# A change to a kernel

A Trainium2 kernel in Tile. Each change is traced through the code before it is run; then its result is given, and at the end why.

## The inputs

From the reference program:

~~~python
D_MODEL = 1024
BATCH = 1
SEQ = 1024
DEPTH = 1
GRID_W = 64
CTX_LEN = 256
EPS = 1e-6
CONV_W = 4
N_BRANCH = 3
S5_WIDTH = D_MODEL // 2
S5_GROUP = 16
S5_GROUPS = S5_WIDTH // S5_GROUP
S5_STATE = 64
M2_HEAD_DIM = 64
M2_INNER = D_MODEL
M2_HEADS = M2_INNER // M2_HEAD_DIM
M2_GROUPS = 4
M2_HPG = M2_HEADS // M2_GROUPS
M2_STATE = 64
M2_CHUNK = 128
M2_CONV_DIM = M2_INNER + 2 * M2_GROUPS * M2_STATE
LRU_WIDTH = D_MODEL // 2
LRU_BLOCKS = 8
LRU_BLOCK = LRU_WIDTH // LRU_BLOCKS
LRU_C = 8.0
N_EXPERTS = 16
CAPACITY = 2
D_EXPERT = D_MODEL
D_IN = S5_WIDTH + M2_INNER + M2_CONV_DIM + 2 * M2_HEADS + 2 * LRU_WIDTH + N_BRANCH * D_MODEL
kernel_name = 'hybrid_s5_ssd_rglru_ecmoe_diffusion'
~~~

The reference program's inputs, by name, type and shape:

~~~text
x: float32 [1, 1024, 1024]
c: float32 [1, 1024]
ctx: float32 [1, 256, 1024]
c_ctx: float32 [1024]
w_mod: float32 [1, 1024, 6144]
b_mod: float32 [1, 6144]
norm1_g: float32 [1, 1024]
norm2_g: float32 [1, 1024]
w_in: float32 [1, 1024, 7200]
s5_lam_re: float32 [1, 2, 32, 64]
s5_lam_im: float32 [1, 2, 32, 64]
s5_log_step: float32 [1, 2, 32]
s5_b_re: float32 [1, 2, 32, 64, 16]
s5_b_im: float32 [1, 2, 32, 64, 16]
s5_c_re: float32 [1, 2, 32, 16, 64]
s5_c_im: float32 [1, 2, 32, 16, 64]
s5_d: float32 [1, 512]
s5_w_glu: float32 [1, 512, 2048]
m2_conv_w: float32 [1, 4, 1536]
m2_conv_b: float32 [1, 1536]
m2_dt_bias: float32 [1, 2, 16]
m2_a_log: float32 [1, 2, 16]
m2_d: float32 [1, 16]
m2_norm_g: float32 [1, 1024]
m2_w_out: float32 [1, 1024, 1024]
lru_conv_w: float32 [1, 4, 512]
lru_conv_b: float32 [1, 512]
lru_w_a: float32 [1, 2, 8, 64, 64]
lru_b_a: float32 [1, 2, 512]
lru_w_x: float32 [1, 2, 8, 64, 64]
lru_b_x: float32 [1, 2, 512]
lru_lam: float32 [1, 2, 512]
lru_w_out: float32 [1, 512, 1024]
w_o: float32 [1, 1024, 1024]
moe_w_router: float32 [1, 1024, 16]
moe_w1: float32 [1, 16, 1024, 1024]
moe_w3: float32 [1, 16, 1024, 1024]
moe_w2: float32 [1, 16, 1024, 1024]
final_norm_g: float32 [1024]
~~~

## The kernel

This version passes the check below. Parts that the changes do not touch are left out, as marked.

~~~python
import math
from contextlib import ExitStack
import concourse.bass as bass
import concourse.tile as tile
from concourse import mybir
from concourse._compat import with_exitstack
F32 = mybir.dt.float32
F32R = mybir.dt.float32r
U32 = mybir.dt.uint32
I32 = mybir.dt.int32
AF = mybir.ActivationFunctionType
ALU = mybir.AluOpType
AX = mybir.AxisListType
PSUM = bass.MemoryType.PSUM
DRAM = bass.MemoryType.DRAM
P = 128
D = 1024
KC = 8
S = 1024
SC = 256
ST = S + SC
# ... lines 22 to 31 left out
OFF_U, OFF_Z, OFF_XBC, OFF_DT, OFF_XL, OFF_GL, OFF_G = 0, 512, 1536, 3072, 3104, 3616, 4128
def dap(t, off, dims):
    return bass.AP(tensor=t.tensor, offset=t.offset + off, ap=[list(d) for d in dims])
@with_exitstack
def backbone(ctx: ExitStack, tc: tile.TileContext, I, out, dbg=None, stop=None):
    nc = tc.nc
    V, A, G, T, Y = nc.vector, nc.scalar, nc.gpsimd, nc.tensor, nc.sync
    def emit(name, t, dt=F32):
        if dbg is None:
            return
        shape = tuple(t.shape)
        o = nc.dram_tensor("dbg_" + name, shape, dt, kind="ExternalOutput").ap()
        Y.dma_start(o, t)
        dbg.append("dbg_" + name)
    cp = ctx.enter_context(tc.tile_pool(name="const", bufs=1))
    dr = ctx.enter_context(tc.tile_pool(name="dram", bufs=1, space=DRAM))
# ... lines 48 to 52 left out
    def bank(name):
        return bankh[0](name)
    def pbank(name):
        return psp.tile([P, 512], F32, tag="pp", name=name, bufs=3)
    ident = cp.tile([P, P], F32, name="ident")
    jp = cp.tile([P, P], F32, name="jp")
    G.iota(jp, pattern=[[1, P]], base=0, channel_multiplier=-1, allow_small_or_imprecise_dtypes=True)
    V.tensor_scalar(ident, jp, 0.0, None, op0=ALU.is_equal)
    mle = cp.tile([P, P], F32, name="mle")
    V.tensor_scalar(mle, jp, 0.0, None, op0=ALU.is_ge)
    mge = cp.tile([P, P], F32, name="mge")
    V.tensor_scalar(mge, jp, 0.0, None, op0=ALU.is_le)
# ... lines 65 to 77 left out
    ccols = cp.tile([P, 64], F32, name="ccols")
    with tc.tile_pool(name="pq", bufs=1, reuse_waits="tile") as pq:
# ... lines 80 to 83 left out
        for nm, src, n in (("b_mod", I["b_mod"], 48), ("n1g", I["norm1_g"], 8), ("m2g", I["m2_norm_g"], 8),
                           ("m2cb", I["m2_conv_b"], 12), ("lcb", I["lru_conv_b"], 4),                            ("lba", I["lru_b_a"], 8), ("lbx", I["lru_b_x"], 8), ("llam", I["lru_lam"], 8)):
            Y.dma_start(prow[at:at + n, :], dap(src, 0, [[P, n], [1, P]]))
# ... lines 87 to 89 left out
        Y.dma_start(crow[0:48, :], dap(I["m2_conv_w"], 0, [[P, 48], [1, P]]))
        Y.dma_start(crow[48:64, :], dap(I["lru_conv_w"], 0, [[P, 16], [1, P]]))
        pb = bank("pb_par")
        T.transpose(pb[:, 0:P], prow, ident)
        T.transpose(pb[:, P:P + 64], crow, ident[:64, :64])
        V.tensor_copy(pcols, pb[:, 0:P])
        V.tensor_copy(ccols, pb[:, P:P + 64])
    def pc(nm, k):
        return pcols[:, PC[nm] + k:PC[nm] + k + 1]
    with tc.tile_pool(name="p0", bufs=1, reuse_waits="tile") as p0:
        craw = p0.tile([P, KC, 2], F32, name="craw")
        Y.dma_start(craw[:, :, 0], dap(I["c"], 0, [[KC, P], [1, KC]]))
        Y.dma_start(craw[:, :, 1], dap(I["c_ctx"], 0, [[KC, P], [1, KC]]))
        scc = cp.tile([P, KC, 2], F32, name="scc")
        A.activation(scc, craw, AF.Silu)
        ss = p0.tile([P, 10], F32, name="ss")
# ... lines 106 to 112 stand in the diff
            jk = p0.tile([P, D], mybir.dt.bfloat16, tag="jk", name=f"jk{i}", bufs=1)
            A.activation(jk, xt, AF.Square, accum_out=ss[:, i:i + 1])
            v = p0.tile([P, 4], F32, tag="v", name=f"v{i}", bufs=3)
            V.tensor_scalar(v[:, 0:1], ss[:, i:i + 1], 1.0 / D, EPS, op0=ALU.mult, op1=ALU.add)
            A.activation(v[:, 1:2], v[:, 0:1], AF.Sqrt)
# ... lines 118 to 120 left out
            V.tensor_scalar(v[:, 3:4], v[:, 3:4], -0.5, 1.5, op0=ALU.mult, op1=ALU.add)
            V.tensor_mul(v[:, 2:3], v[:, 2:3], v[:, 3:4])
            V.tensor_scalar(xt, xt, v[:, 2:3], None, op0=ALU.mult)
            for h in range(2):
                tb = bank(f"xtb{i}_{h}")
                for q in range(4):
                    T.transpose(tb[:, q * P:(q + 1) * P], xt[:, (4 * h + q) * P:(4 * h + q + 1) * P], ident)
                for q in range(4):
                    k = 4 * h + q
                    dst = xhT[k][:, i * P:(i + 1) * P]
                    if q % 2 == 0:
                        A.copy(dst, tb[:, q * P:(q + 1) * P])
# ... lines 133 to 164 left out
    def load_w(src, ld, col, m, nk, nm):
        with tc.high_priority(offset=WPRI):
            raw = wp.tile([P, nk, m], F32, tag="raw", name="raw_" + nm, bufs=3)
            Y.dma_start(raw, dap(src, col, [[ld, P], [P * ld, nk], [1, m]]))
# ... lines 169 to 173 left out
    def mm3(ps, wh, wl, xh, xl, nk, first=True, last=True):
        for k in range(nk):
            T.matmul(ps, wh(k), xh(k), start=(first and k == 0), stop=False)
            T.matmul(ps, wh(k), xl(k), start=False, stop=False)
            T.matmul(ps, wl(k), xh(k), start=False, stop=(last and k == nk - 1))
    def proj(col, m, joint, nm, evac):
        hi, lo = load_w(I["w_in"], 7200, col, m, KC, nm)
        chunks = [(0, 512, hxh, hxl, 0), (512, 512, hxh, hxl, 512)]
        if joint:
            chunks.append((1024, 256, hch, hcl, 0))
        for (t0, n, xh, xl, s0) in chunks:
            ps = pbank(f"pj_{nm}_{t0}")
            mm3(ps[:m, :n], lambda k: hi[:, k, :], lambda k: lo[:, k, :], lambda k: xh[:, k, s0:s0 + n], lambda k: xl[:, k, s0:s0 + n], KC)
# ... lines 187 to 199 stand in the diff
        NT = 19
        lam = p1.tile([P, 2, 32], F32, name="lam")
        pl = bank("pl")
        for e, nm in enumerate(("s5_lam_re", "s5_lam_im")):
            ln = p1.tile([32, 2, 64], F32, tag="ln", name=f"ln{e}", bufs=2)
            Y.dma_start(ln, dap(I[nm], 0, [[64, 32], [2048, 2], [1, 64]]))
            T.transpose(pl[:, e * 32:(e + 1) * 32], ln.rearrange("g d p -> g (d p)"), ident[:32, :32])
        V.tensor_copy(lam, pl[:, 0:64].rearrange("p (e g) -> p e g", e=2))
        step = p1.tile([P, 32], F32, name="step")
        for d in range(2):
            Y.dma_start(step[64 * d:64 * d + 64, :], dap(I["s5_log_step"], 32 * d, [[0, 64], [1, 32]]))
        A.activation(step, step, AF.Exp)
        arai = p1.tile([P, 2, 32], F32, name="arai")
        V.tensor_mul(arai, lam, step[:, None, :].to_broadcast([P, 2, 32]))
        a8 = p1.tile([P, 2, 32], F32, name="a8")
        V.tensor_scalar(a8, arai, 8.0, None, op0=ALU.mult)
        nA = p1.tile([P, NT], F32, name="nA")
        io = lambda t, st, n, b: G.iota(t, pattern=[[st, n]], base=b, channel_multiplier=0, allow_small_or_imprecise_dtypes=True)
# ... lines 218 to 225 stand in the diff
        io(nJ[0:64, 0:32], -1, 32, 31)
        io(nJ[64:128, 0:32], 1, 32, 0)
        io(nJ[0:64, 32:160], 1, 128, 0)
        io(nJ[64:128, 32:160], -1, 128, 127)
        pidx = p1.tile([64, 4], F32, name="pidx")
        G.iota(pidx[:, 0:1], pattern=[[1, 1]], base=0, channel_multiplier=1, allow_small_or_imprecise_dtypes=True)
        par = p1.tile([64, 2], F32, name="par")
        for q, b in enumerate((16.0, 32.0, 48.0)):
# ... lines 234 to 236 left out
        V.tensor_scalar(par[:, 0:1], par[:, 1:2], -1.0, 1.0, op0=ALU.mult, op1=ALU.add)
        eye16 = p1.tile([64, 16], F32, name="eye16")
        V.reduce_sum(eye16, ident[0:64, 0:64].rearrange("p (g o) -> p o g", o=16), axis=AX.X)
        d16 = p1.tile([64, 8], F32, name="d16")
        Y.dma_start(d16, dap(I["s5_d"], 0, [[1, 64], [64, 8]]))
        def sincos(ang, tmp, co, si):
            V.tensor_scalar(tmp, ang, INV_2PI, MAGIC, op0=ALU.mult, op1=ALU.add)
            V.tensor_scalar(tmp, tmp, MAGIC, None, op0=ALU.subtract)
            V.scalar_tensor_tensor(ang, tmp, -RC1, ang, op0=ALU.mult, op1=ALU.add)
            V.scalar_tensor_tensor(ang, tmp, -RC2, ang, op0=ALU.mult, op1=ALU.add)
            V.tensor_scalar(ang, ang, -math.pi, math.pi, op0=ALU.max, op1=ALU.min)
            A.activation(si, ang, AF.Sin)
            A.activation(tmp, ang, AF.Sin, scale=0.5)
            A.activation(tmp, tmp, AF.Square)
            V.tensor_scalar(co, tmp, -2.0, 1.0, op0=ALU.mult, op1=ALU.add)
        pw = p1.tile([P, 2, 32, NT], F32, name="pw")
# ... lines 253 to 259 stand in the diff
            nb = nA[:, None, :].to_broadcast(shp)
            V.tensor_mul(ang, arai[:, 1, :, None].to_broadcast(shp), nb)
            V.tensor_mul(mag, arai[:, 0, :, None].to_broadcast(shp), nb)
            A.activation(mag, mag, AF.Exp)
            sincos(ang, tmp, pw[:, 0], pw[:, 1])
            V.tensor_mul(pw[:, 0], pw[:, 0], mag)
            V.tensor_mul(pw[:, 1], pw[:, 1], mag)
            den = q4("den", 256).rearrange("p (a g) -> p a g", a=8)
# ... lines 268 to 283 left out
            Bn = [q4(f"Bn{e}", 512).rearrange("p (g i) -> p g i", i=16) for e in range(2)]
            for e, nm in enumerate(("s5_b_re", "s5_b_im")):
                for d in range(2):
                    Y.dma_start(Bn[e][64 * d:64 * d + 64], dap(I[nm], 32768 * d, [[16, 64], [1024, 32], [1, 16]]))
# ... lines 288 to 298 left out
            for e, nm in enumerate(("s5_c_re", "s5_c_im")):
                cb_ = bank(f"cb{e}")
                for b in range(4):
                    ct_ = p1.tile([P, 2, 64], F32, tag="ln", name=f"cld{e}{b}", bufs=2)
                    Y.dma_start(ct_, dap(I[nm], b * P * 64, [[64, P], [32768, 2], [1, 64]]))
# ... lines 304 to 311 stand in the diff
                if t0 < S:
                    h = t0 // 512
                    A.copy(u[:, :, 32 + h:160:2], ps.rearrange("p (t w) -> p t w", w=64))
# ... lines 315 to 321 stand in the diff
            ctile, half = divmod(hb, 2)
            g0 = 4 * hb
            gsl = slice(g0, g0 + 4)
            t5 = lambda nm, n=640: p1.tile([P, n], F32, tag="tt", name=f"{nm}{hb}", bufs=4)
            sh3 = [P, 4, 160]
            ang = t5("ra").rearrange("p (g c) -> p g c", g=4)
            tmp = t5("rt").rearrange("p (g c) -> p g c", g=4)
            co = p1.tile(sh3, F32, tag="co", name=f"co{hb}", bufs=S5B["co"])
            si = p1.tile(sh3, F32, tag="si", name=f"si{hb}", bufs=S5B["si"])
            V.tensor_mul(ang, a8[:, 1, gsl, None].to_broadcast(sh3), nJ[:, None, :].to_broadcast(sh3))
            sincos(ang, tmp, co, si)
            mc = p1.tile([P, 4, 32], F32, tag="mc", name=f"mc{hb}", bufs=1)
            V.tensor_mul(mc, a8[:, 0, gsl, None].to_broadcast([P, 4, 32]), nJ[:, None, 0:32].to_broadcast([P, 4, 32]))
            A.activation(mc, mc, AF.Exp)
            V.tensor_mul(co[:, :, 0:32], co[:, :, 0:32], mc)
            V.tensor_mul(si[:, :, 0:32], si[:, :, 0:32], mc)
            rho = p1.tile([P, 4, P], F32, tag="rho", name=f"rho{hb}", bufs=S5B["rho"])
            r8 = p1.tile([P, 4], F32, tag="r8", name=f"r8{hb}", bufs=2)
            A.activation(r8, a8[:, 0, gsl], AF.Exp)
# ... lines 341 to 375 left out
            G.tensor_mul(vg(tg), c_i, gr)
            G.tensor_add(Gt[:, 1], Gt[:, 1], tg)
            kf = bank(f"kf{hb}")
            kb = bank(f"kb{hb}")
            for jj in range(2):
                for e in range(2):
                    g = 2 * jj + e
                    lh = lambda h, q: cB[h, 2 * q, g0 + 2 * jj:g0 + 2 * jj + 2, :].rearrange("p g i -> p (g i)")
                    r = slice(32 * jj, 32 * jj + 32)
                    for q in range(2):
                        T.matmul(kf[r, e * 128:e * 128 + 128], lh(slice(0, 64), q), Gt[0:64, q, g, 0:128], start=(q == 0), stop=(q == 1))
                        T.matmul(kb[r, e * 144:e * 144 + 144], lh(slice(64, 128), q), Gt[64:128, q, g, :], start=(q == 0), stop=(q == 1))
            rsb = p1.tile([64, 240], F32, tag="rsb", name=f"rsb{hb}", bufs=2)
            for e in range(2):
                for o, src in ((slice(0, 112), kb[0:64, e * 144 + 32:e * 144 + 144]), (slice(112, 240), kf[0:64, e * 128:e * 128 + 128]),
                               (slice(112, 128), kb[0:64, e * 144:e * 144 + 16])):
                    if e == 0 and o.stop != 128:
                        V.tensor_scalar(rsb[:, o], src, par[:, 0:1], None, op0=ALU.mult)
                    else:
                        V.scalar_tensor_tensor(rsb[:, o], src, par[:, e:e + 1], rsb[:, o], op0=ALU.mult, op1=ALU.add)
# ... lines 396 to 413 stand in the diff
                    T.matmul(cx[:, e, g, :], Pm[:, e, g, :], U[:, g * 160:g * 160 + 32], start=True, stop=True)
            fin = p1.tile([P, 2, 4], F32, tag="fin", name=f"fin{hb}", bufs=2)
            ta = p1.tile([P, 2, 4, 32], F32, tag="ta", name=f"ta{hb}", bufs=1)
            wr, wi = co[:, :, 0:32], si[:, :, 0:32]
# ... lines 418 to 426 left out
            for e in range(2):
                vp = bank(f"vp{hb}_{e}").rearrange("p (g c) -> p g c", g=4)
                for g in range(4):
                    T.matmul(vp[0:64, g, :], Pm[:, e, g, 0:64], U[:, g * 160 + 31:g * 160 + 159], start=True, stop=True)
                    T.matmul(vp[64:128, g, :], Pm[:, e, g, 64:128], U[:, g * 160 + 33:g * 160 + 161], start=True, stop=True)
# ... lines 432 to 443 left out
            for e in range(2):
# ... lines 445 to 447 left out
                V.tensor_tensor_scan(w[0:64, :], rf[0:64, :], w[0:64, :], 0.0, op0=ALU.mult, op1=ALU.add)
                V.tensor_tensor_scan(w[64:128, ::-1], rf[64:128, ::-1], w[64:128, ::-1], 0.0, op0=ALU.mult, op1=ALU.add)
            E2 = [t5("ea"), t5("eb")]
# ... lines 451 to 454 left out
            V.tensor_mul(v3(tw), v3(W[1]), cx_)
            V.scalar_tensor_tensor(E2[1][:, 0:512], E2[1][:, 0:512], -1.0, tw[:, 0:512], op0=ALU.mult, op1=ALU.subtract)
            yp = bank(f"yp{hb}").rearrange("p (g c) -> p g c", g=4)
            for g in range(4):
# ... lines 459 to 476 stand in the diff
            def ev(ps, t0, n):
                o = 2 + t0 if t0 < S else 1029
                A.copy(xp[:, o:o + n], ps[:, :n])
            proj(col, P, True, nm, ev)
            ac = p1.tile([P, 1283], F32, tag="ac", name="ac_" + nm, bufs=3)
            A.activation(ac, xp[:, 0:1283], AF.Identity, bias=bias, scale=wcol(0))
            for k in range(1, 4):
# ... lines 484 to 511 stand in the diff
                A.activation(dtT[:, t0:t0 + n], ps[:32, :n], AF.Identity, bias=dtb)
            proj(OFF_DT, 32, True, "dt", dt_ev)
            pd = bank("pd")
            for c in range(10):
                T.transpose(pd[:, c * 32:c * 32 + 32], dtT[:, c * P:(c + 1) * P], ident[:32, :32])
# ... lines 517 to 520 left out
        for ctile in range(4):
            u_proj(ctile)
        dt_task()
        for hb in range(8):
            if hb < 7:
                s5_tab(hb + 1)
            s5_dat(hb)
            n = 3 if hb < 4 else 2
            for _ in range(n):
# ... lines 530 to 533 left out
    if dbg is not None:
        emit("s5", s5_dram)
    cstack.close()
    def softplus(x, n, pool, nm):
        t = [pool.tile([P, n], F32, tag=f"sp{q}", name=f"sp{q}_{nm}", bufs=1) for q in range(3)]
        A.activation(t[0], x, AF.Abs)
        A.activation(t[0], t[0], AF.Exp, scale=-1.0)
        V.tensor_scalar(t[1], t[0], 2.0, None, op0=ALU.add)
# ... lines 542 to 545 left out
        for q in (13, 11, 9, 7, 5, 3):
            V.scalar_tensor_tensor(t[2], t[2], 1.0 / q, t[1], op0=ALU.add, op1=ALU.mult)
        V.scalar_tensor_tensor(t[2], t[2], 1.0, t[0], op0=ALU.add, op1=ALU.mult)
        V.tensor_scalar(t[1], x, 0.0, None, op0=ALU.max)
# ... lines 550 to 557 stand in the diff
        softplus(dt, 320, p2, "d")
        dtv = dt.rearrange("p (c d h) -> p c d h", c=10, d=2)
        arow = p2.tile([P, 32], F32, name="arow")
        Y.dma_start(arow, dap(I["m2_a_log"], 0, [[0, P], [1, 32]]))
        A.activation(arow, arow, AF.Exp)
        la = p2.tile(n3, F32, name="la")
        V.scalar_tensor_tensor(la.rearrange("p c d h -> p c (d h)"), dt.rearrange("p (c e) -> p c e", c=10), -1.0,
                               arow[:, None, :].to_broadcast([P, 10, 32]), op0=ALU.mult, op1=ALU.mult)
        lf = la.rearrange("p c d h -> p (c d h)")
        pA = bank("pA")
# ... lines 568 to 604 stand in the diff
        ssum = p2.tile([P, S], F32, name="ssum")
        cf = lambda k: (8, 9)[k] if k < 2 else k - 2
        cb = lambda k: (9, 8)[k] if k < 2 else 9 - k
        def states():
            Sp = None
            v16 = lambda t: t.rearrange("p (h e) -> p h e", h=16)
            for k in range(9):
# ... lines 612 to 618 stand in the diff
                        T.matmul(st[g // 2][64 * d:64 * d + 64, (g % 2) * 256:(g % 2 + 1) * 256],
                                 xk[:, D + 64 * g:D + 64 * g + 64], xd[:, 256 * g:256 * g + 256], start=True, stop=True)
                Sn = p2.tile([P, D], F32, tag="Sn", name=f"Sn{k}", bufs=2)
                if k > 0:
                    V.tensor_mul(v16(Sn), v16(Sp), decS[:, k, :, None].to_broadcast([P, 16, 64]))
                for q in range(2):
                    sl = slice(q * 512, (q + 1) * 512)
                    if k == 0:
                        V.tensor_copy(Sn[:, sl], st[q])
# ... lines 628 to 660 stand in the diff
            V.tensor_mul(CB[:, 0], pcb[:, 0:P], mle)
            V.tensor_mul(CB[:, 1], pcb[:, 0:P], mge)
            for d in range(2):
                for h in range(4):
                    V.tensor_scalar(rowb[:, d, h], rowb[:, d, h], XA[:, c, d, 4 * g + h:4 * g + h + 1], 0.0, op0=ALU.subtract, op1=ALU.min)
            A.activation(rowb, rowb, AF.Exp)
            for d in range(2):
                for h in range(4):
                    V.scalar_tensor_tensor(rowb[:, d, h], rowb[:, d, h], dtv[:, c, d, 4 * g + h:4 * g + h + 1], CB[:, d], op0=ALU.mult, op1=ALU.mult)
            G.tensor_mul(dec, dec, Cd[:, None, :].to_broadcast([P, 4, P]))
            if c % 4 == 0:
                for t in range(2):
                    yps[t] = bank(f"yps{g}{c}{t}")
            for t in range(2):
# ... lines 675 to 701 stand in the diff
                for q in range(2):
                    wm = p2.tile([P, 1024], F32, tag="wm2", name=f"wm{half}{j}{q}", bufs=2)
                    Y.dma_start(wm, dap(I["w_mod"], j * 6 * D + 2 * D + half * 2 * D + q * D, [[KC * 6 * D, P], [1, 1024]]))
                    for n in range(2):
                        r = 32 * (2 * q + n)
                        T.matmul(pm[r:r + 1, :], scc[:, j, 0:1], wm[:, n * 512:(n + 1) * 512], start=(j == 0), stop=(j == KC - 1))
            for n in range(4):
                mr = p2.tile([P, 512], F32, tag="mr", name=f"mr{half}{n}", bufs=1)
                r = slice(32 * n, 32 * n + 1)
                Y.dma_start(mr[r], dap(I["b_mod"], 2 * D + half * 2 * D + n * 512, [[1, 1], [1, 512]]))
                V.tensor_add(mr[r], mr[r], pm[r, :])
                Y.dma_start(dap(modd, half * 2 * D + n * 512, [[1, 1], [1, 512]]), mr[r])
# ... lines 714 to 724 left out
        rbc = p2.tile([P, S], F32, tag="xd", name="rbc", bufs=2)
        for h in range(2):
            pr_ = bank(f"rb{h}")
            T.matmul(pr_, ones, ssum[:, h * 512:(h + 1) * 512], start=True, stop=True)
            sl = rbc[:, h * 512:(h + 1) * 512]
            V.tensor_scalar(sl, pr_, 1.0 / D, EPS, op0=ALU.mult, op1=ALU.add)
        A.activation(rbc, rbc, AF.Sqrt)
# ... lines 732 to 738 stand in the diff
    mgd = [dr.tile([KC, P, S], F32, name=f"mgd{i}") for i in range(2)]
    mstack = ExitStack()
    def load_y(pool, src, n, scale=None):
        hi, lo = [], []
        for k in range(n):
            raw = pool.tile([P, S], F32, tag="mg", name="yraw", bufs=2)
            Y.dma_start(raw, src[k])
            if scale is not None:
                V.tensor_scalar(raw, raw, scale(k), None, op0=ALU.mult)
# ... lines 748 to 751 left out
            hi.append(a)
            lo.append(b)
        return hi, lo
    def sigm(pool, ps, nm):
# ... lines 756 to 764 stand in the diff
            if prev is not None:
                Y.dma_start(mg, prev[d])
            for h in range(2):
                sl = slice(h * 512, (h + 1) * 512)
                po = []
                for q, (wh, wl) in enumerate(ws):
                    ps = bank(f"bo{nm}{d}{h}{q}")
                    mm3(ps, lambda k: wh[:, k, :], lambda k: wl[:, k, :], lambda k: hi[k][:, sl], lambda k: lo[k][:, sl], n)
                    po.append(ps)
                pg = pbank(f"bg{nm}{d}{h}")
                mm3(pg, lambda k: gw[0][:, k, :], lambda k: gw[1][:, k, :], lambda k: hxh[:, k, sl], lambda k: hxl[:, k, sl], KC)
                with tc.high_priority(offset=WPRI):
                    sg = sigm(pool, pg, "sgg")
                    if len(po) == 2:
                        s2 = sigm(pool, po[1], "sgl")
                        V.tensor_mul(s2, s2, po[0])
                        V.tensor_mul(mg[:, sl], s2, sg)
                    else:
                        if rbc is not None:
                            G.tensor_mul(sg, sg, rbc[:, sl])
                        V.tensor_mul(sg, sg, po[0])
                        V.tensor_add(mg[:, sl], mg[:, sl], sg)
            done(d, mg)
    with tc.tile_pool(name="p3a", bufs=1, reuse_waits="tile") as p3a:
        lsp = p3a.tile([P, 8], F32, name="lsp")
        V.tensor_scalar(lsp, pcols[:, PC["llam"]:PC["llam"] + 8], -1.0, None, op0=ALU.mult)
        softplus(lsp, 8, p3a, "l")
        lsc = p3a.tile([P, 2, 8], F32, name="lsc")
        V.tensor_scalar(lsc[:, 0], lsp, -8.0, None, op0=ALU.mult)
# ... lines 794 to 800 stand in the diff
            G.memset(lw, 0.0)
            for e, nm in enumerate(("lru_w_a", "lru_w_x")):
                for hh in range(2):
                    Y.dma_start(lw[64 * hh:64 * hh + 64, e, :, 64 * hh:64 * hh + 64],
                                dap(I[nm], (2 * t + hh) * 4096, [[64, 64], [8 * 4096, 2], [1, 64]]))
            hs = None
# ... lines 807 to 813 stand in the diff
                a, q = lt("la"), lt("lq")
                A.activation(a, r, AF.Exp, scale=lsc[:, 0, 4 * d + t:4 * d + t + 1])
                A.activation(r, r, AF.Tanh, scale=lsc[:, 1, 4 * d + t:4 * d + t + 1])
                V.tensor_mul(q, a, a)
                V.scalar_tensor_tensor(q, q, 1.0, r, op0=ALU.add, op1=ALU.mult)
                A.activation(q, q, AF.Sqrt)
# ... lines 820 to 845 stand in the diff
        a = mp.tile([P, S], F32R, name=f"mhi{d}")
        b = mp.tile([P, S], F32R, name=f"mlo{d}")
        A.copy(a, mg)
        V.tensor_sub(b, mg, a.bitcast(F32))
        ms.append((a, b))
        if dbg is not None:
            emit(f"merged{d}", mg)
    with tc.tile_pool(name="p3c", bufs=1, reuse_waits="tile") as p3c:
        branch(p3c, lru_dram, 4, I["lru_w_out"], D, 2, "l", mgd[1], mdone)
    hstack.close()
    wstack.close()
    accd = dr.tile([S, D], F32, name="accd")
    h2d = dr.tile([S, D], F32, name="h2d")
    rp = ctx.enter_context(tc.tile_pool(name="rp", bufs=1, reuse_waits="tile"))
    affT = rp.tile([16, S], F32, name="affT")
    def rstd_of(ssq, v):
        V.tensor_scalar(v[:, 0:1], ssq, 1.0 / D, EPS, op0=ALU.mult, op1=ALU.add)
# ... lines 863 to 869 left out
    with tc.tile_pool(name="p4", bufs=1, reuse_waits="tile") as p4:
# ... lines 871 to 881 left out
        bc = {}
        for nm, r in (("m2", 0), ("m3", 1), ("m4", 2)):
            t = p4.tile([P, D], F32, name="bc_" + nm)
# ... lines 885 to 891 left out
        for i in range(8):
# ... lines 893 to 901 left out
                    V.tensor_mul(xr[:, sl], ps, bc["m2"][:, sl])
# ... lines 903 to 927 left out
            lt = bank(f"lt{i}")
# ... lines 929 to 952 left out
    with tc.tile_pool(name="p5", bufs=1, reuse_waits="tile") as p5:
# ... lines 954 to 1000 left out
        def stage_b(e, hid):
            X = tsplit(hid, f"h{e}")
            py = [psp5.tile([P, 512], F32, tag="py", name=f"py_{e}{n}", bufs=2) for n in range(2)]
            mm_e(py, X, I["moe_w2"], e, "w2")
            ys = p5.tile([P, D], F32, tag="ysm", name=f"ysm{e}", bufs=2)
# ... lines 1006 to 1013 left out
        prev = None
        for e in range(16):
# ... lines 1016 to 1018 left out
            prev = (e, hid)
# ... lines 1020 to 1031 left out
def build(inputs, dbg=None, stop=None):
# ... lines 1033 to 1035 left out
    arrays, I = {}, {}
    for name in _INS:
        a = np.ascontiguousarray(inputs[name])
        arrays[f"in_{name}_dram"] = a
        I[name] = nc.dram_tensor(f"in_{name}_dram", a.shape, mybir.dt.from_np(a.dtype), kind="ExternalInput").ap()
    out = nc.dram_tensor("out_0_dram", (1, S, D), F32, kind="ExternalOutput").ap()
    with tile.TileContext(nc) as tc:
        backbone(tc, I, out, dbg=dbg, stop=stop)
# ... lines 1044 to 1049 left out
~~~

## The check

Each version is built for the chip and then run in the instruction-level simulator with its race detector on. The run must end, and the outputs must be finite and agree with the reference within bounds. A version can fail by a data race, a semaphore race, a deadlock, NaN or inf, wrong values, a read of memory that it has not written, or a refusal by the build. The simulator fills memory that was never written with NaN and refuses most reads of bytes that still belong to an earlier tile. Tile gives a tile its slot at its first write; tiles of one tag take their slots in the order in which the code first writes them, while other ready work may be reordered; a deadlock over slots is found when the kernel is built.

## Change 1, to the kernel above

~~~diff
--- before.py
+++ after.py
@@ -106,7 +106,7 @@
         xhT = [p0.tile([P, ST], F32, name=f"xhT{k}") for k in range(KC)]
         xts = []
         for i in range(10):
-            xt = p0.tile([P, D], F32, tag="xt", name=f"xt{i}", bufs=6)
+            xt = p0.tile([P, D], F32, tag="xt", name=f"xt{i}", bufs=5)
             src = I["x"] if i < 8 else I["ctx"]
             Y.dma_start(xt, dap(src, (i % 8) * P * D, [[D, P], [1, D]]))
             xts.append(xt)
@@ -187,13 +187,14 @@
             with tc.high_priority(offset=WPRI):
                 evac(ps, t0, n)
     s5_dram = dr.tile([4, P, S], F32, name="s5_dram")
-    xcd = [dr.tile([P, ST], F32, name=f"xcd{t}") for t in range(4)]
+    xcd = [dr.tile([P, 1283], F32, name=f"xcd{t}") for t in range(4)]
     gld = [dr.tile([P, S], F32, name=f"gld{t}") for t in range(4)]
-    xbcd = [dr.tile([P, ST], F32, name=f"xbcd{t}") for t in range(12)]
+    xbcd = [dr.tile([P, 2, S], F32, name=f"xbcd{t}") for t in range(4)]
+    bcd = [dr.tile([P, 2, S], F32, name=f"bcd{t}") for t in range(4)]
     dt = cp.tile([P, 320], F32, name="dt")
-    xtd = dr.tile([10, P, 1280], F32, name="xtd")
-    entd = dr.tile([8, P, D], F32, name="entd")
-    szd = dr.tile([8, P, S], F32, name="szd")
+    xed = dr.tile([10, P, 4, 512], F32, name="xed")
+    btd = dr.tile([10, P, 256], F32, name="btd")
+    szd = [dr.tile([P, 2, S], F32, name=f"szd{t}") for t in range(4)]
     dtb = cp.tile([32, 1], F32, name="dtb")
     Y.dma_start(dtb, dap(I["m2_dt_bias"], 0, [[1, 32], [1, 1]]))
     with tc.tile_pool(name="p1", bufs=1, reuse_waits="tile") as p1:
@@ -218,8 +219,8 @@
         io(nA[0:64, 0:9], 1, 9, 0)
         io(nA[64:128, 0:1], 1, 1, 0)
         io(nA[64:128, 1:9], -1, 8, 8)
-        io(nA[0:64, 9:17], -1, 8, 7)
-        io(nA[64:128, 9:17], 1, 8, 0)
+        io(nA[0:64, 9:17], 1, 8, 0)
+        io(nA[64:128, 9:17], -1, 8, 7)
         io(nA[:, 17:18], 1, 1, 1)
         io(nA[:, 18:19], 1, 1, 8)
         nJ = p1.tile([P, 160], F32, name="nJ")
@@ -253,7 +254,7 @@
         if True:
             shp = [P, 32, NT]
             q5 = lambda nm, n: p1.tile([P, 640], F32, tag="tt", name=nm, bufs=4)[:, 0:n]
-            q4 = lambda nm, n: p1.tile([P, 512], F32, tag="td", name=nm, bufs=6)[:, 0:n]
+            q4 = lambda nm, n: p1.tile([P, 512], F32, tag="td", name=nm, bufs=5)[:, 0:n]
             ang = q5("ang", 32 * NT).rearrange("p (g b) -> p g b", b=NT)
             mag = q5("mag", 32 * NT).rearrange("p (g b) -> p g b", b=NT)
             tmp = q5("tmp", 32 * NT).rearrange("p (g b) -> p g b", b=NT)
@@ -304,8 +305,8 @@
                     T.transpose(cb_[:, b * P:(b + 1) * P], ct_.rearrange("r d p -> r (d p)"), ident)
                 V.tensor_copy(Cn[:, e], cb_)
         Cv = Cn.rearrange("p e (g o) -> p e g o", o=16)
-        ud = [dr.tile([P, 8, 160], F32, name=f"ud{c}") for c in range(4)]
-        yd = [dr.tile([P, 8, P], F32, name=f"yd{c}") for c in range(4)]
+        ud = [dr.tile([P, 640], F32, name=f"ud{c}") for c in range(8)]
+        yd = [dr.tile([P, 4, P], F32, name=f"yd{c}") for c in range(8)]
         def u_proj(ctile):
             u = p1.tile([P, 8, 160], F32, tag="ac", name=f"ush{ctile}", bufs=3)
             def ev(ps, t0, n):
@@ -315,7 +316,8 @@
                 else:
                     A.copy(u[:, :, 0:32], ps[:, :n].rearrange("p (c t) -> p t c", t=8))
             proj(OFF_U + ctile * P, P, True, f"u{ctile}", ev)
-            Y.dma_start(ud[ctile], u)
+            for g in range(8):
+                Y.dma_start(dap(ud[2 * ctile + g // 4], (g % 4) * 160 + 7 * 16 * 640, [[640, 16], [-16 * 640, 8], [1, 160]]), u[16 * g:16 * g + 16])
         rd = [dr.tile([64, 240], F32, name=f"rd{h}") for h in range(8)]
         st5 = {}
         def s5_tab(hb):
@@ -396,18 +398,16 @@
             V.scalar_tensor_tensor(rsb[:, 112:128], eye16, d16[:, hb:hb + 1], rsb[:, 112:128], op0=ALU.mult, op1=ALU.add)
             Y.dma_start(rd[hb], rsb)
             M = p1.tile([P, 4, P], F32, tag="M", name=f"M{hb}", bufs=S5B["M"])
-            for s in range(8):
-                Y.dma_start(M[16 * s:16 * s + 16], dap(rd[hb], (7 - s) * 16, [[240, 16], [16 * 240, 4], [1, P]]))
+            for g in range(4):
+                Y.dma_start(M[:, g, :], dap(rd[hb], g * 3840, [[16, 8], [240, 16], [1, P]]))
             st5[hb] = (co, si, rho, Pm, Gt, M)
         def s5_dat(hb):
             ctile, half = divmod(hb, 2)
-            t5 = lambda nm, n=512: p1.tile([P, n], F32, tag="td", name=f"{nm}{hb}", bufs=6)
+            t5 = lambda nm, n=512: p1.tile([P, n], F32, tag="td", name=f"{nm}{hb}", bufs=5)
             co, si, rho, Pm, Gt, M = st5.pop(hb)
             U = p1.tile([P, 641], F32, tag="U", name=f"U{hb}", bufs=2)
             G.memset(U[:, 640:641], 0.0)
-            for s in range(8):
-                Y.dma_start(U[16 * s:16 * s + 16, 0:640].rearrange("i (g c) -> i g c", g=4),
-                            dap(ud[ctile], (half * 64 * 8 + s) * 160, [[1280, 16], [16 * 1280, 4], [1, 160]]))
+            Y.dma_start(U[:, 0:640], ud[hb])
             cx = bank(f"cx{hb}").rearrange("p (e g c) -> p e g c", e=4, g=4)
             for e in range(2):
                 for g in range(4):
@@ -459,18 +459,18 @@
                 T.matmul(yp[:, g, :], M[:, g, :], U[:, g * 160 + 32:g * 160 + 160], start=True, stop=False)
                 T.matmul(yp[:, g, :], Gt[:, 0, g, 16:144], v3(E2[0])[:, g, :], start=False, stop=False)
                 T.matmul(yp[:, g, :], Gt[:, 1, g, 16:144], v3(E2[1])[:, g, :], start=False, stop=True)
-            ys = p1.tile([P, 4, P], F32, tag="td", name=f"ys{hb}", bufs=6)
+            ys = p1.tile([P, 4, P], F32, tag="td", name=f"ys{hb}", bufs=5)
             A.copy(ys, yp)
-            for s in range(8):
-                Y.dma_start(dap(yd[ctile], (half * 64 * 8 + s) * P, [[8 * P, 16], [16 * 8 * P, 4], [1, P]]), ys[16 * s:16 * s + 16])
+            Y.dma_start(yd[hb], ys)
             if half == 1:
                 yl = p1.tile([P, 8, P], F32, tag="ac", name=f"yl{ctile}", bufs=3)
-                Y.dma_start(yl, yd[ctile])
+                for g in range(8):
+                    Y.dma_start(yl[16 * g:16 * g + 16], dap(yd[2 * ctile + g // 4], (g % 4) * P, [[512, 16], [16 * 512, 8], [1, P]]))
                 yn = p1.tile([P, S], F32, tag="ac", name=f"yn{ctile}", bufs=3)
                 A.activation(yn.rearrange("p (h t w) -> p t w h", h=2, t=8), yl.rearrange("p t (w h) -> p t w h", h=2), AF.Gelu_apprx_tanh)
                 Y.dma_start(s5_dram[ctile], yn)
         def conv_proj(col, wcol, bias, nm, func, dst, tok=None):
-            xp = p1.tile([P, 1286], F32, tag="xp", name="xp_" + nm, bufs=1)
+            xp = p1.tile([P, 1286], F32, tag="xp", name="xp_" + nm, bufs=2)
             G.memset(xp[:, 0:2], 0.0)
             G.memset(xp[:, 1026:1029], 0.0)
             G.memset(xp[:, 1285:1286], 0.0)
@@ -484,28 +484,41 @@
                 V.scalar_tensor_tensor(ac, xp[:, k:k + 1283], wcol(k), ac, op0=ALU.mult, op1=ALU.add)
             if func is not None:
                 A.activation(ac, ac, func)
-            Y.dma_start(dst[:, 0:S], ac[:, 0:S])
-            Y.dma_start(dst[:, S:ST], ac[:, 1027:1283])
             if tok is None:
+                dst(ac)
+                return
+            dst(ac)
+            if tok >= 10:
                 return
             for (c0, n) in ((8, 2), (0, 4), (4, 4)):
                 tb = bank(f"xtb_{nm}{c0}")
                 for q in range(n):
                     o = (c0 + q) * P if c0 < 8 else 1027 + q * P
                     T.transpose(tb[:, q * P:(q + 1) * P], ac[:, o:o + P], ident)
-                ts_ = p1.tile([P, 512], F32, tag="td", name=f"ts_{nm}{c0}", bufs=6)
+                ts_ = p1.tile([P, 512], F32, tag="td", name=f"ts_{nm}{c0}", bufs=5)
                 A.copy(ts_[:, 0:n * P], tb[:, 0:n * P])
-                Y.dma_start(dap(xtd, c0 * P * 1280 + tok, [[1280, P], [P * 1280, n], [1, P]]), ts_[:, 0:n * P].rearrange("p (c e) -> p c e", c=n))
+                if tok < 8:
+                    o = dap(xed, c0 * P * 2048 + (tok // 2) * 512 + (tok % 2) * P, [[2048, P], [P * 2048, n], [1, P]])
+                else:
+                    o = dap(btd, c0 * P * 256 + (tok - 8) * P, [[256, P], [P * 256, n], [1, P]])
+                Y.dma_start(o, ts_[:, 0:n * P].rearrange("p (c e) -> p c e", c=n))
         def xl_task(t):
-            conv_proj(OFF_XL + t * P, lambda k: ccols[:, 48 + 4 * k + t:49 + 4 * k + t], pc("lcb", t), f"xl{t}", None, xcd[t])
+            conv_proj(OFF_XL + t * P, lambda k: ccols[:, 48 + 4 * k + t:49 + 4 * k + t], pc("lcb", t), f"xl{t}", None, lambda ac: Y.dma_start(xcd[t], ac))
         def gl_task(t):
             def ev(ps, t0, n):
-                gt = p1.tile([P, 512], F32, tag="td", name=f"gt{t}_{t0}", bufs=6)
+                gt = p1.tile([P, 512], F32, tag="td", name=f"gt{t}_{t0}", bufs=5)
                 A.activation(gt, ps, AF.Gelu_apprx_tanh)
                 Y.dma_start(gld[t][:, t0:t0 + n], gt)
             proj(OFF_GL + t * P, P, False, f"gl{t}", ev)
+        def xb_store(t, ac):
+            if t < 8:
+                Y.dma_start(xbcd[t // 2][:, t % 2, :], ac[:, 0:S])
+                return
+            for gg in range(2):
+                for cpy in range(2):
+                    Y.dma_start(bcd[2 * (t % 2) + gg][64 * cpy:64 * cpy + 64, (t - 8) // 2, :], ac[64 * gg:64 * gg + 64, 0:S])
         def xb_task(t):
-            conv_proj(OFF_XBC + t * P, lambda k: ccols[:, 12 * k + t:12 * k + t + 1], pc("m2cb", t), f"xb{t}", AF.Silu, xbcd[t], None if t >= 10 else t * P)
+            conv_proj(OFF_XBC + t * P, lambda k: ccols[:, 12 * k + t:12 * k + t + 1], pc("m2cb", t), f"xb{t}", AF.Silu, lambda ac: xb_store(t, ac), t)
         def dt_task():
             dtT = p1.tile([32, ST], F32, tag="ac", name="dtT", bufs=3)
             def dt_ev(ps, t0, n):
@@ -550,8 +563,8 @@
         V.scalar_tensor_tensor(x, t[2], 2.0, t[1], op0=ALU.mult, op1=ALU.add)
     lru_dram = dr.tile([4, P, S], F32, name="lru_dram")
     modd = dr.tile([4, D], F32, name="modd")
-    m2_dram = dr.tile([8, P, S], F32, name="m2_dram")
-    rowsd = dr.tile([2, 32, S], F32, name="rowsd")
+    m2_dram = [dr.tile([P, 2, S], F32, name=f"m2_dram{g}") for g in range(4)]
+    rowsd = dr.tile([4, 2, 4, S], F32, name="rowsd")
     rbd = dr.tile([1, S], F32, name="rbd")
     with tc.tile_pool(name="p2", bufs=1, reuse_waits="tile") as p2:
         n3 = [P, 10, 2, 16]
@@ -568,37 +581,31 @@
         T.matmul(pA[:, 0:320], mle, lf, start=True, stop=True)
         pT = bank("pT")
         T.matmul(pT[:, 0:320], ones, lf, start=True, stop=True)
+        pB = bank("pB")
+        T.matmul(pB[:, 0:320], mge, lf, start=True, stop=True)
         XA = p2.tile(n3, F32, name="XA")
-        pAv = pA[:, 0:320].rearrange("p (c d h) -> p c d h", c=10, d=2)
-        V.tensor_copy(XA[:, :, 0], pAv[:, :, 0])
-        V.tensor_sub(XA[:, :, 1], la[:, :, 1], pAv[:, :, 1])
+        for d, pp_ in ((0, pA), (1, pB)):
+            V.tensor_copy(XA[:, :, d], pp_[:, 0:320].rearrange("p (c d h) -> p c d h", c=10, d=2)[:, :, d])
         At = p2.tile(n3, F32, name="At")
         V.tensor_copy(At.rearrange("p c d h -> p (c d h)"), pT[:, 0:320])
         dtd = p2.tile(n3, F32, name="dtd")
-        V.tensor_sub(dtd[:, :, 0], At[:, :, 0], XA[:, :, 0])
-        V.tensor_scalar(dtd[:, :, 1], XA[:, :, 1], -1.0, None, op0=ALU.mult)
+        V.tensor_sub(dtd, At, XA)
         V.tensor_scalar(dtd, dtd, 0.0, None, op0=ALU.min)
         A.activation(dtd, dtd, AF.Exp)
         V.tensor_mul(dtd, dtd, dtv)
-        dout = p2.tile([P, 8, 2, 16], F32, name="dout")
-        V.tensor_copy(dout[:, :, 0], XA[:, 0:8, 0])
-        V.tensor_add(dout[:, :, 1], At[:, 0:8, 1], XA[:, 0:8, 1])
-        V.tensor_scalar(dout, dout, 0.0, None, op0=ALU.min)
-        A.activation(dout, dout, AF.Exp)
         decS = p2.tile([P, 10, 16], F32, name="decS")
         A.activation(decS[0:64, 0:2], At[0:64, 8:10, 0], AF.Exp)
         A.activation(decS[0:64, 2:10], At[0:64, 0:8, 0], AF.Exp)
         A.activation(decS[64:128, 0:2], At[64:128, 8:10, 1][:, ::-1], AF.Exp)
         A.activation(decS[64:128, 2:10], At[64:128, 0:8, 1][:, ::-1], AF.Exp)
-        for e, src in enumerate((XA, dout)):
-            rw = p2.tile([32, S], F32, tag="Sn", name=f"rw{e}", bufs=2)
-            for h in range(2):
-                pr_ = bank(f"prw{e}{h}")
-                for q in range(4):
-                    c = 4 * h + q
-                    T.transpose(pr_[0:32, q * P:(q + 1) * P], src[:, c].rearrange("p d h -> p (d h)"), ident)
-                V.tensor_copy(rw[:, h * 512:(h + 1) * 512], pr_[0:32, :])
-            Y.dma_start(rowsd[e], rw)
+        rw = p2.tile([32, S], F32, tag="Sn", name="rw", bufs=2)
+        for h in range(2):
+            pr_ = bank(f"prw{h}")
+            for q in range(4):
+                T.transpose(pr_[0:32, q * P:(q + 1) * P], XA[:, 4 * h + q].rearrange("p d h -> p (d h)"), ident)
+            V.tensor_copy(rw[:, h * 512:(h + 1) * 512], pr_[0:32, :])
+        for d in range(2):
+            Y.dma_start(dap(rowsd, d * 4 * S, [[8 * S, 4], [S, 4], [1, S]]), rw[16 * d:16 * d + 16])
         Dc = p2.tile([P, 8], F32, name="Dc")
         for hh in range(2):
             Y.dma_start(Dc[64 * hh:64 * hh + 64, :], dap(I["m2_d"], hh, [[0, 64], [2, 8]]))
@@ -612,7 +619,8 @@
                 st = [bank(f"st{k}_{q}") for q in range(2)]
                 for d, c in ((0, cf(k)), (1, cb(k))):
                     xk = p2.tile([P, 1280], F32, tag="xk", name=f"xk{k}{d}", bufs=3)
-                    Y.dma_start(xk, xtd[c])
+                    Y.dma_start(xk[:, 0:D].rearrange("p (g e) -> p g e", g=4), xed[c][:, :, 0:256])
+                    Y.dma_start(xk[:, D:D + 256], btd[c])
                     xd = p2.tile([P, D], F32, tag="xd", name=f"xd{k}{d}", bufs=2)
                     G.tensor_mul(v16(xd), v16(xk[:, 0:D]), dtd[:, c, d, :, None].to_broadcast([P, 16, 64]))
                     for g in range(4):
@@ -628,33 +636,28 @@
                     else:
                         V.tensor_add(Sn[:, sl], Sn[:, sl], st[q])
                 if k > 0:
-                    Y.dma_start(entd[cf(k + 1)][0:64], Sn[0:64])
-                    Y.dma_start(entd[cb(k + 1)][64:128], Sn[64:128])
+                    Y.dma_start(xed[cf(k + 1)][0:64, :, 256:512], Sn[0:64].rearrange("p (g e) -> p g e", g=4))
+                    Y.dma_start(xed[cb(k + 1)][64:128, :, 256:512], Sn[64:128].rearrange("p (g e) -> p g e", g=4))
                 Sp = Sn
         def z_task(t):
             def ev(ps, t0, n):
                 zt = p2.tile([P, 512], F32, tag="zt", name=f"zt{t}{t0}", bufs=2)
                 A.activation(zt, ps, AF.Silu)
-                Y.dma_start(szd[t][:, t0:t0 + n], zt)
+                Y.dma_start(szd[t // 2][:, t % 2, t0:t0 + n], zt)
             proj(OFF_Z + t * P, P, False, f"z{t}", ev)
         yps = {}
         def chunk(g, c):
             q0 = c * P
-            r0 = 64 * (g % 2)
-            xt = p2.tile([P, 256], F32, tag="xt", name=f"xt{g}{c}", bufs=3)
-            Y.dma_start(xt, xtd[c][:, 256 * g:256 * g + 256])
-            Ent = p2.tile([P, 256], F32, tag="Ent", name=f"Ent{g}{c}", bufs=3)
-            Y.dma_start(Ent, entd[c][:, 256 * g:256 * g + 256])
-            Bc = p2.tile([64, P], F32, tag="Bc", name=f"Bc{g}{c}", bufs=3)
-            Y.dma_start(Bc, xbcd[8 + g // 2][r0:r0 + 64, q0:q0 + P])
-            Cd = p2.tile([P, P], F32, tag="Cd", name=f"Cd{g}{c}", bufs=3)
+            xe = p2.tile([P, 512], F32, tag="xe", name=f"xe{g}{c}", bufs=3)
+            Y.dma_start(xe, xed[c][:, g, :])
+            bc_ = p2.tile([P, 2, P], F32, tag="bc", name=f"bc{g}{c}", bufs=3)
+            Y.dma_start(bc_, bcd[g][:, :, q0:q0 + P])
+            Bc, Cd = bc_[0:64, 0, :], bc_[:, 1, :]
             rowb = p2.tile([P, 2, 4, P], F32, tag="rowb", name=f"rowb{g}{c}", bufs=3)
+            Y.dma_start(rowb.rearrange("p d h q -> p (d h) q"), dap(rowsd, g * 8 * S + q0, [[0, P], [S, 8], [1, P]]))
             dec = p2.tile([P, 4, P], F32, tag="dec", name=f"dec{g}{c}", bufs=2)
             for d in range(2):
-                Y.dma_start(Cd[64 * d:64 * d + 64, :], xbcd[10 + g // 2][r0:r0 + 64, q0:q0 + P])
-                o = (d * 16 + 4 * g) * S + q0
-                Y.dma_start(rowb[:, d], dap(rowsd[0], o, [[0, P], [S, 4], [1, P]]))
-                Y.dma_start(dec[64 * d:64 * d + 64], dap(rowsd[1], o, [[0, 64], [S, 4], [1, P]]))
+                A.activation(dec[64 * d:64 * d + 64], rowb[64 * d:64 * d + 64, d], AF.Exp)
             pcb = bank(f"pcb{g}{c}")
             T.matmul(pcb[:, 0:P], Bc, Cd[0:64, :], start=True, stop=True)
             CB = p2.tile([P, 2, P], F32, tag="CB", name=f"CB{g}{c}", bufs=2)
@@ -675,27 +678,26 @@
                 for hh in range(2):
                     h = 2 * t + hh
                     o_ = yps[t][64 * hh:64 * hh + 64, (c % 4) * P:(c % 4 + 1) * P]
-                    xh_ = xt[:, h * 64:(h + 1) * 64]
+                    xh_ = xe[:, h * 64:(h + 1) * 64]
                     T.matmul(o_, xh_, rowb[:, 0, h], start=True, stop=False)
                     T.matmul(o_, xh_, rowb[:, 1, h], start=False, stop=False)
-                    T.matmul(o_, Ent[:, h * 64:(h + 1) * 64], dec[:, h], start=False, stop=True)
+                    T.matmul(o_, xe[:, 256 + h * 64:256 + (h + 1) * 64], dec[:, h], start=False, stop=True)
             if c % 4 == 3:
+                cs = slice((c // 4) * 512, (c // 4 + 1) * 512)
+                xq = p2.tile([P, 2, 512], F32, tag="xq", name=f"xq{g}{c}", bufs=1)
+                Y.dma_start(xq, xbcd[g][:, :, cs])
+                zq = p2.tile([P, 2, 512], F32, tag="zq", name=f"zq{g}{c}", bufs=1)
+                Y.dma_start(zq, szd[g][:, :, cs])
                 for t in range(2):
-                    cs = slice((c // 4) * 512, (c // 4 + 1) * 512)
                     tt = 2 * g + t
-                    xq = p2.tile([P, 512], F32, tag="xq", name=f"xq{g}{c}{t}", bufs=2)
-                    Y.dma_start(xq, xbcd[tt][:, cs])
-                    zq = p2.tile([P, 512], F32, tag="zq", name=f"zq{g}{c}{t}", bufs=2)
-                    Y.dma_start(zq, szd[tt][:, cs])
-                    V.scalar_tensor_tensor(xq, xq, Dc[:, tt:tt + 1], yps[t], op0=ALU.mult, op1=ALU.add)
-                    V.tensor_mul(xq, xq, zq)
-                    Y.dma_start(m2_dram[tt][:, cs], xq)
+                    V.scalar_tensor_tensor(xq[:, t], xq[:, t], Dc[:, tt:tt + 1], yps[t], op0=ALU.mult, op1=ALU.add)
+                    V.tensor_mul(xq[:, t], xq[:, t], zq[:, t])
                     if tt == 0:
-                        A.activation(ssum[:, cs], xq, AF.Square)
+                        A.activation(ssum[:, cs], xq[:, t], AF.Square)
                     else:
-                        sq = p2.tile([P, 512], F32, tag="zq", name=f"sq{g}{c}{t}", bufs=2)
-                        A.activation(sq, xq, AF.Square)
-                        G.tensor_add(ssum[:, cs], ssum[:, cs], sq)
+                        A.activation(zq[:, t], xq[:, t], AF.Square)
+                        G.tensor_add(ssum[:, cs], ssum[:, cs], zq[:, t])
+                Y.dma_start(m2_dram[g][:, :, cs], xq)
         def mod_task(half):
             pm = bank(f"pm2_{half}")
             for j in range(KC):
@@ -732,7 +734,7 @@
         V.reciprocal(rbc, rbc)
         Y.dma_start(rbd, rbc[0:1, :])
     if dbg is not None:
-        emit("m2", m2_dram); emit("rbc", rbd)
+        [emit(f"m2{g}", m2_dram[g]) for g in range(4)]; emit("rbc", rbd)
     if stop == "p2":
         hstack.close()
         return
@@ -756,9 +758,11 @@
         t = pool.tile([P, 512], F32, tag="sg", name=nm, bufs=3)
         A.activation(t, ps, AF.Sigmoid)
         return t
-    def branch(pool, src, n, w, wcols, gate, nm, prev, done, scale=None, rbc=None):
+    def branch(pool, src, n, w, wcols, gate, nm, prev, done, scale=None, rbc=None, hook=None):
         hi, lo = load_y(pool, src, n, scale)
         for d in range(KC):
+            if hook is not None:
+                hook(d)
             ws = [load_w(w, wcols, c0 + d * P, P, n, f"{nm}{d}_{c0}") for c0 in range(0, wcols, D)]
             gw = load_w(I["w_in"], 7200, OFF_G + gate * D + d * P, P, KC, f"{nm}g{d}")
             mg = pool.tile([P, S], F32, tag="mg", name=f"mg{nm}{d}", bufs=2)
@@ -794,7 +798,7 @@
         V.tensor_scalar(lsc[:, 1], lsp, 8.0, None, op0=ALU.mult)
         SQE = math.sqrt(EPS)
         def lru_tile(t):
-            lt = lambda nm, b=1: p3a.tile([P, ST], F32, tag=nm, name=f"{nm}{t}", bufs=b)
+            lt = lambda nm, b=1: p3a.tile([P, 1283], F32, tag=nm, name=f"{nm}{t}", bufs=b)
             xc = lt("lxc")
             Y.dma_start(xc, xcd[t])
             lw = p3a.tile([P, 2, 2, P], F32, tag="lw", name=f"lw{t}", bufs=1)
@@ -807,7 +811,7 @@
             for d in range(2):
                 r, ig = lt("lr"), lt("li")
                 for e, (dst, bn) in enumerate(((r, "lba"), (ig, "lbx"))):
-                    for (t0, n) in ((0, 512), (512, 512), (1024, 256)):
+                    for (t0, n) in ((0, 512), (512, 512), (1027, 256)):
                         ps = bank(f"lps{t}{d}{e}{t0}")
                         T.matmul(ps[:, :n], lw[:, e, d, :], xc[:, t0:t0 + n], start=True, stop=True)
                         A.activation(dst[:, t0:t0 + n], ps[:, :n], AF.Sigmoid, bias=pc(bn, 4 * d + t))
@@ -820,26 +824,25 @@
                 V.tensor_mul(ig, ig, xc)
                 V.scalar_tensor_tensor(ig, q, SQE, ig, op0=ALU.max, op1=ALU.mult)
                 if d == 0:
-                    V.tensor_tensor_scan(q[:, S:ST], a[:, S:ST], ig[:, S:ST], 0.0, op0=ALU.mult, op1=ALU.add)
+                    V.tensor_tensor_scan(q[:, 1027:1283], a[:, 1027:1283], ig[:, 1027:1283], 0.0, op0=ALU.mult, op1=ALU.add)
                     hs = p3a.tile([P, S], F32, tag="lh", name=f"lh{t}", bufs=1)
-                    V.tensor_tensor_scan(hs, a[:, 0:S], ig[:, 0:S], q[:, ST - 1:ST], op0=ALU.mult, op1=ALU.add)
+                    V.tensor_tensor_scan(hs, a[:, 0:S], ig[:, 0:S], q[:, 1282:1283], op0=ALU.mult, op1=ALU.add)
                 else:
-                    V.tensor_tensor_scan(q[:, S:ST][:, ::-1], a[:, S:ST][:, ::-1], ig[:, S:ST][:, ::-1], 0.0, op0=ALU.mult, op1=ALU.add)
-                    V.tensor_tensor_scan(q[:, 0:S][:, ::-1], a[:, 0:S][:, ::-1], ig[:, 0:S][:, ::-1], q[:, S:S + 1], op0=ALU.mult, op1=ALU.add)
+                    V.tensor_tensor_scan(q[:, 1027:1283][:, ::-1], a[:, 1027:1283][:, ::-1], ig[:, 1027:1283][:, ::-1], 0.0, op0=ALU.mult, op1=ALU.add)
+                    V.tensor_tensor_scan(q[:, 0:S][:, ::-1], a[:, 0:S][:, ::-1], ig[:, 0:S][:, ::-1], q[:, 1027:1028], op0=ALU.mult, op1=ALU.add)
                     V.tensor_add(hs, hs, q[:, 0:S])
                     gl = a[:, 0:S]
                     Y.dma_start(gl, gld[t])
                     V.tensor_mul(hs, hs, gl)
                     Y.dma_start(lru_dram[t], hs)
-        branch(p3a, s5_dram, 4, I["s5_w_glu"], 2 * D, 0, "s", None, lambda d, mg: Y.dma_start(mgd[0][d], mg))
-        for t in range(4):
-            lru_tile(t)
+        branch(p3a, s5_dram, 4, I["s5_w_glu"], 2 * D, 0, "s", None, lambda d, mg: Y.dma_start(mgd[0][d], mg),
+               hook=lambda d: lru_tile(d // 2) if d % 2 == 0 else None)
     if dbg is not None:
         emit("lru", lru_dram)
     with tc.tile_pool(name="p3b", bufs=1, reuse_waits="tile") as p3b:
         rbc = p3b.tile([P, S], F32, name="rbc3")
         Y.dma_start(rbc, dap(rbd, 0, [[0, P], [1, S]]))
-        branch(p3b, m2_dram, 8, I["m2_w_out"], D, 1, "m", mgd[0], lambda d, mg: Y.dma_start(mgd[1][d], mg), scale=lambda k: pc("m2g", k), rbc=rbc)
+        branch(p3b, [m2_dram[k // 2][:, k % 2, :] for k in range(8)], 8, I["m2_w_out"], D, 1, "m", mgd[0], lambda d, mg: Y.dma_start(mgd[1][d], mg), scale=lambda k: pc("m2g", k), rbc=rbc)
     mp = tc.alloc_tile_pool(name="mp", bufs=1, reuse_waits="tile", side="right")
     ms = []
     def mdone(d, mg):
~~~

### Trace

1. The diff in order:
- xt `bufs` 6 to 5.
- DRAM: `xcd` becomes [P,1283], `xbcd` 4×[P,2,S], with `bcd`, `xed`, `btd` and `szd` new or reshaped.
- `nA[:, 9:17]`: halves swapped.
- Tag "td": 6 to 5.
- `ud`/`yd`: one tile per hb, with the u store, U load, M load and y path rewritten.
- Tag "xp": 1 to 2.
- `conv_proj`: `dst` becomes a callable, `tok` a tile index. `xb_store` is new.
- p2: `m2_dram` and `rowsd` reshaped, `pB` added, `dout` removed, `dec` computed from `rowb`, loads merged, epilogue over [P,2,512].
- `branch`: a `hook`, with `lru_tile` called inside the first branch.
- `lru_tile`: tiles 1280 to 1283 wide, context columns moved from 1024 to 1027.
- p3b: reads slices of `m2_dram`.

2. xt. Each `xt` of iteration i is normalised and transposed in the same iteration, and the printed lines never return to `xts`. With five slots, xt5 takes xt0's slot after its transposes. Nothing printed needs six live. Uses of `xts` in left-out lines cannot be settled.

3. Does the S5 reordering keep source time consistent? The u store writes to offset (g%4)*160 + 7*16*640 with t step -16*640, so ud row is 16*(7-t)+i. For t=0 it is rows 112..127, for t=7 rows 0..15, lowest offset 0, so in bounds. M block s' reads `[16, 8]`: offset 16*s'. Formerly block s read (7-s)*16. So s'=7-s in both M and U. The P exponents at 9:17 were 7-s forward and are now s' forward, the same value; backward s becomes 7-s'. The three changes agree. The left-out lines that build `Pm` are taken as using 9:17 for the source time.

4. Output side. yd[hb] row is 16*t+o, width 512. The yl load takes (g%4)*128, o step 512, t step 16*512: yl[16g+o, t, c]. Last: g=7 reads yd[2*ctile+1] at 384, highest element 384+15*512+7*8192+127 = 65535, the last one. `ud` for ctile comes from eight stores; hb=2*ctile+1 reads the g 4..7 part. Both are written by u_proj before s5_dat.

5. Operand shapes: M[:, g, :] is [128,128] against an [8,16,128] source, and `rw[16 * d:16 * d + 16]` is [16,1024] against [4,4,1024]. Element counts match, 16384 and 16384. The partition side steps only in dim 0 and the multi-dim side is DRAM, so the Trainium skill's DMA rule on SBUF partitions ("Rules for kernel authors") is kept. Whether the builder insists on equal shapes is not shown; it remains a small risk.

6. td at five and xp at two. The net in p1 is +5144 - 2048 = 3096 bytes per partition before padding. The total cannot be formed because pool lines are left out. In the printed part of s5_dat only a few td tiles live together; the middle is left out.

7. Conv outputs. `ac` is produced over all 1283 columns: `A.activation(ac, xp[:, 0:1283], ...)`, and xp's pads at 0:2, 1026:1029, 1285 are memset. So `xcd[t]` is fully written, columns 1024..1026 included. xb_store: t=8,9 give index 0 (B), t=10,11 index 1 (C). Group 2*(t%2)+gg matches the old 8+g//2 with rows 64*(g%2). Both copies fill 128 partitions.

8. xed. Tok 0: column 0; tok 7: 3*512+128. Each group has 256 x columns. Entry states go to 256:512; for k=1..8, cf(k+1) is 0..7 and cb(k+1) is 7..0. All eight chunks have both halves before `chunk` reads xed[c][:, g, :]. Chunks 8 and 9 are read only at 0:256.

9. Does the backward decay survive? `mge` is one where j<=p, so pB is the inclusive suffix sum, total minus exclusive prefix. The old XA was minus the exclusive prefix. `rowb - XA` is a difference, so the total cancels. dtd = At - XA = exclusive prefix, as before. The old dout backward was At + XA, equal to the new XA. `dec` is Exp of rowb before the in-place subtraction; the code writes the dec activation first, so the dependency tracker orders the overwrite after it. rowsd row g*8+d*4+h matches the write from rw row 16d+4g+h.

10. Epilogue. zq[:, t] is overwritten with the square after the product has used it, then added to ssum; the xq store follows both t. m2_dram[k//2][:, k%2, :] gives each old row tile. The `hook` calls lru_tile 0..3 at d=0,2,4,6, and lru_dram is read only in p3c.

11. LRU tiles. `lt` now makes [P, 1283]. xc is loaded whole. For r and ig the only writers before use are
`for (t0, n) in ((0, 512), (512, 512), (1027, 256))` with `A.activation(dst[:, t0:t0 + n], ps[:, :n], AF.Sigmoid, ...)`.
Trips: 0:512, 512:1024, 1027:1283. Does anything write columns 1024, 1025, 1026? The lines between `r, ig = lt("lr"), lt("li")` and `a, q = lt("la"), lt("lq")` are all shown by the hunk, and the only memset near is on `lw`. No line writes them.

12. Who reads them? `A.activation(a, r, AF.Exp, scale=...)` takes r whole, 1283 columns. The Tanh on r and `V.tensor_mul(ig, ig, xc)` do likewise. Before the change, the chunks 0, 512, 1024+256 covered all of 1280, so the whole-tile read was covered. Now three columns (12 bytes per partition) in r and in ig are read unwritten, on the very first pass t=0, d=0. The scans use 0:1024 and 1027:1283, so the values would never reach hs. But the read itself is made, on every schedule. The bytes are either never written or left by an earlier pool's tile; from d=1 on, by the previous `lr` or `li`.

13. Weighing. The gap of step 11 is certain. The bytes may be fresh NaN, though the pool lies in space most likely used by p1 or p2, and either way the first fault is the read of unwritten bytes. Shape acceptance and the left-out space totals are only possibilities. The forecast is a refused read at the first Exp over `r` in `lru_tile(0)`.

Verdict before the run: it reads memory that it has not written, or goes out of bounds (chance of passing: 6 in 100).

### Result

The version read memory that it had not written, or went out of bounds.

~~~text
RuntimeError: Attempt to read data for sbuf tensor lr0_7157 (id: 787) accessed memory that's potentially conflicting with
  - wm170_6173 (line 705, id: 663)
~~~

## Trying a fix

Steps 11 and 12 found this fault. `lr0_7157` (id 787) is `r` of `lru_tile(0)`; the earlier owner of the bytes in its unwritten gap is `wm170_6173` (id 663, line 705), the weight tile of `mod_task` with half 1, j 7, q 0.

~~~diff
--- before.py
+++ after.py
@@ -812,5 +812,5 @@
                 r, ig = lt("lr"), lt("li")
                 for e, (dst, bn) in enumerate(((r, "lba"), (ig, "lbx"))):
-                    for (t0, n) in ((0, 512), (512, 512), (1027, 256)):
+                    for (t0, n) in ((0, 512), (512, 512), (1024, 259)):
                         ps = bank(f"lps{t}{d}{e}{t0}")
                         T.matmul(ps[:, :n], lw[:, e, d, :], xc[:, t0:t0 + n], start=True, stop=True)
~~~

The third chunk now writes 1024 to 1282, so `r` and `ig` are whole before every whole-tile read. Its source `xc` is whole, and the three extra columns hold finite convolution results that no scan reads. 259 columns fit one PSUM bank, and no tile grows. The remaining risk is a later fault in the moved calls, the p3b slices or the values of the rewritten S5 and decay paths, all of which recount correctly. Chance of passing: 88 in 100.

The patched version passed the check.

The run confirms that 1024 to 1282 closes the gap in `r` and `ig`; the patched version was not run on a chip. It cures the fault and gives up nothing of the change, at the price of three discarded columns per context matmul. Clearing `r[:, 1024:1027]` and `ig[:, 1024:1027]` is another place. The forecast's "all of which recount correctly" goes too far: the S5 values also rest on left-out lines.

## Why change 1 failed

By the check's stated rule, most reads of bytes that still belong to an earlier tile are refused, here even where the result is discarded. Before the change, 1024:1280 ended flush with the tile.

On a chip the code indicates no harm (not run). The operations between are columnwise. The scans use 0:S and 1027:1283 with seeds at 1282 or 1027, and only `hs` is stored. Stale numbers would stay in the gap, so only the checker objects.

The trace in hindsight. The forecast was right, and steps 11 and 12 decided it. Step 12 left open whether the bytes were fresh or an earlier pool's; the message settles that for `lr0`: a p2 tile held them.

These recounts hold: 5144 - 2048 = 3096 before padding, the last `yd` element 65535, 16384 elements on each side, and 12 bytes per partition.

Step 5's shape doubt, step 6's space doubt and step 2's doubt about `xts` are closed by the patched version passing. Steps 2, 3 and 6 leaned on left-out lines. Step 13's guess about placement is one that the message bears out.

To carry over. When a tile is widened to carry a gap between two data ranges, list the columns that each writer covers and compare them with every later whole-tile read. Even where the result is discarded, this simulator refuses most reads of a gap whose bytes still belong to an earlier tile.
